# A change to a kernel

A Trainium2 kernel in raw Bass. Each change is traced through the code before it is run; then its result is given, and at the end why.

## The inputs

From the reference program:

~~~python
D_MODEL = 1024
BATCH = 1
SEQ = 1024
DEPTH = 1
HEAD_DIM = 64
D_ATTN = D_MODEL // 2
N_HEADS = D_ATTN // HEAD_DIM
DILATED_GROUPS = ((128, 1), (512, 4), (2048, 16))
N_GROUPS = len(DILATED_GROUPS)
N_QKV = 3 * N_GROUPS * N_HEADS * HEAD_DIM
D_HYENA = D_MODEL // 2
HYENA_ORDER = 2
FILTER_EMB = 33
FILTER_WIDTH = 64
DECAY_TARGET = 1e-2
FAST_DECAY_PCT = 0.3
SLOW_DECAY_PCT = 1.5
N_IN = N_QKV + D_ATTN + 3 * D_HYENA + D_HYENA + 2 * D_MODEL
DEEPNORM_ALPHA = (2 * DEPTH) ** 0.25
DEEPNORM_BETA = (8 * DEPTH) ** -0.25
LN_EPS = 1e-5
D_MIX = D_MODEL
SSM_WIDTH = D_MIX // 2
SSM_GROUP = 16
SSM_GROUPS = SSM_WIDTH // SSM_GROUP
SSM_STATE = 64
MLA_HEADS = 4
QK_NOPE = 128
QK_ROPE = 64
QK_DIM = QK_NOPE + QK_ROPE
V_HEAD = 128
MLA_WIDTH = MLA_HEADS * V_HEAD
Q_LORA = 256
KV_LORA = 128
PLE_DIM = 256
ROPE_THETA = 10000.0
Q_BLOCK = 128
RMS_EPS = 1e-6
DT_MIN = 1e-3
DT_MAX = 1e-1
MAX_POS_OFFSET = 4096
DEEPNORM_ALPHA_2 = (2 * DEPTH) ** 0.25
D_IN = sum(IN_SPLITS)
def setup_inputs(seed=0):
    out = dict(first_inputs(seed))
    for name, value in second_inputs(seed + 1).items():
        if name != "x":
            out[name + "_2"] = value
    return out
def setup_inputs(seed=0):
    import zlib
    import numpy as np
    out = dict(_drawn_inputs(seed))
    spreads = {}
    factors = {'b_ada': 4.304,
     'b_in': 5.459,
     'conv_b': 4.704,
     'filt_bias': 3.695,
     'b_out': 8.0,
     'ln_b': 5.656,
     'ln_emb_b_2': 2.901,
     'a_re_2': 64.0,
     'a_im_2': 64.0,
     'log_dt_2': 64.0,
     'b_re_2': 64.0,
     'b_im_2': 64.0,
     'c_re_2': 64.0,
     'c_im_2': 64.0,
     'w_glu_2': 7.655,
     'b_glu_2': 64.0,
     'q_norm_g_2': 8.0,
     'kv_norm_g_2': 8.0,
     'ln_b_2': 2.841}
    for name, (base, spread) in spreads.items():
        noise = np.random.default_rng([zlib.crc32(name.encode()), seed]).standard_normal(out[name].shape)
        drawn = base * np.exp(spread * noise) if base else spread * noise
        out[name] = __import__('jax').numpy.asarray(drawn.astype(out[name].dtype))
    for name, factor in factors.items():
        out[name] = (out[name] * factor).astype(out[name].dtype)
    return out
~~~

## The kernel

This version passes the check below. Parts that the changes do not touch are left out, as marked.

~~~python
import math
from contextlib import ExitStack
from dataclasses import dataclass
from typing import Callable
import numpy as np
import concourse.bass as bass
from concourse import mybir
fp32 = mybir.dt.float32
fp32r = mybir.dt.float32r
i32 = mybir.dt.int32
ALU = mybir.AluOpType
ACT = mybir.ActivationFunctionType
AX = mybir.AxisListType
P = 128
ARENA = 53200
S = 1024
D = 1024
KT = D // P
NT = S // P
HD = 64
CH = 512
N_QKV = 4608
COL_GATTN = N_QKV
COL_HY = COL_GATTN + CH
COL_R = COL_HY + 4 * CH
# ... lines 26 to 52 left out
def shape_constants():
    f32 = np.float32
    out = {"ident": np.eye(P, dtype=f32)}
# ... lines 56 to 63 left out
    out["deltas"] = np.abs(np.linspace(math.log(1e-2) / 1.5, math.log(1e-2) / 0.3, CH, dtype=f32))
# ... lines 65 to 92 left out
        self.A = self.ctx.enter_context(nc.sbuf_tensor("arena", [P, ARENA], fp32))
        self.base = nc.sbuf_base - ARENA * 4
        self.PS = self.ctx.enter_context(nc.psum_tensor("banks", [P, 8, 512], fp32))
# ... lines 96 to 104 left out
    def at(self, off, *dims):
        assert off + int(np.prod(dims)) <= ARENA, (off, dims)
        return self.shaped(self.A[:, off:off + int(np.prod(dims))], dims)
# ... lines 108 to 136 left out
IDENT = 0
COLS1 = 128
COLS2 = COLS1 + 128
MODT = COLS2 + 64
GATE = MODT + 16
MLPC = GATE + 1024
HYC = MLPC + 8
MCOL = HYC + 36
ONE = MCOL + 1
HT = 1408
# ... lines 147 to 151 left out
SLOT = [HT + 8192 + 4096 * i for i in range(8)]
assert SLOT[7] + 4096 == HT_HI
UB = HT_HI + 8192
MERGED, WRING = SLOT[5], SLOT[7]
GAT = SLOT[2]
# ... lines 157 to 161 left out
def reduced_sine_argument(nc, link, out, x, k, quarter=0.0, signal=None):
# ... lines 163 to 174 left out
def front(K):
    nc, io, PS = K.nc, K.io, K.PS
    flat = lambda banks: banks.rearrange("p a b -> p (a b)")
    tile = lambda slot, i, n=1: K.at(SLOT[slot] + CH * i, n * CH)
    def two(a, b):
        (sa, i), (sb, j) = a, b
        first, step = SLOT[sa] + CH * i, SLOT[sb] + CH * j - SLOT[sa] - CH * i
        assert step >= CH and first + 2 * step <= ARENA
        return K.A[:, first:first + 2 * step].rearrange("p (t c) -> p t c", t=2)[:, :, 0:CH]
    both = lambda slot, i: K.at(SLOT[slot] + CH * i, 2, CH)
    ident, cols1, cols2, modT, gate = K.at(IDENT, P), K.at(COLS1, N_COLS1), K.at(COLS2, 64), K.at(MODT, 16), K.at(GATE, D)
    mlpc, hyc, edge, mcol = K.at(MLPC, 4), K.at(HYC, 12), K.at(HYC + 12, 12, 2), K.at(MCOL, 1)
    hT = K.at(HT, KT, S)
    wada = [K.at(place, KT, 512) for place in (SLOT[1], SLOT[2], SLOT[3], SLOT[4], SLOT[1], SLOT[2])]
    mats = K.at(SLOT[0], 8, 512)
# ... lines 190 to 196 stand in the diff
    wf = K.at(o, 3, P); o += 3 * P
    rows = K.at(o, 2, P); o += 2 * P
    stats, mv, rstd, nmr = K.at(o, NT, 12), K.at(o + 96, NT, 2), K.at(o + 112, NT), K.at(o + 120, NT); o += 128
    assert o <= UB
    o = UB
    ub = K.at(o, S); o += S
    w4_late, delta, bias_late, tcol = K.at(o, CH), K.at(o + CH, CH), K.at(o + 2 * CH, CH), K.at(o + 3 * CH, 16)
    w4, bias_rows, h3 = [w4_late, w4_first], [bias_late, bias_first], gate
    z_rows, x1_rows = K.at(SLOT[6], NT, CH), K.at(SLOT[5], NT, CH)
    x2 = K.at(SLOT[1], 4, S)
    ghy = [K.at(UB, S), K.at(UB + S, S), K.at(SLOT[0], S), K.at(SLOT[0] + S, S)]
    w_slots = K.at(WRING, 2, KT * P)
    w_parts = K.w_parts = [(K.part(f"fr_w{j}_hi", WRING + (2 + j) * KT * P, KT * P), K.part(f"fr_w{j}_rest", WRING + j * KT * P, KT * P)) for j in range(2)]
    K.h_parts = [(K.part(f"h{c}_hi", HT_HI + 2 * S * c, 2, S), K.part(f"h{c}_rest", HT + 2 * S * c, 2, S)) for c in range(KT // 2)]
# ... lines 211 to 213 left out
    spilled = nc.dram_tensor("filter_spectra", (2, P, 8 * CH), fp32, kind="Internal").ap()
# ... lines 215 to 220 left out
    def spectrum(order, l):
        if order == 0:
            return K.at(SLOT[1] + 2 * CH * l, 2, CH)
        return K.at(SLOT[2] + 2 * CH * l if l < 4 else SLOT[5] + 2 * CH * (l - 4), 2, CH)
# ... lines 225 to 228 left out
    def inverse_tiles(l):
        slot, i = ((4, 4), (4, 6), (4, 0), (4, 2), (3, 0), (3, 2), (3, 4), (3, 6))[l]
        return K.at(SLOT[slot] + CH * i, 2, CH)
# ... lines 232 to 236 left out
    with ExitStack() as ctx:
# ... lines 238 to 242 left out
        order, rows_tr, rows_ready = s("order"), s("rows_tr"), s("rows_ready")
        fn_mm, fn_arg, fn_sin = s("fn_mm"), s("fn_arg"), s("fn_sin")
        var, std, nmr_ready, norm_a = s("var"), s("std"), s("nmr"), s("norm_a")
        mod_done, mod_taken, col_done, modT_ready, hyc_ready = s("mod_done"), s("mod_taken"), s("col"), s("modT"), s("hyc")
        gate_sum, gate_out = s("gate_sum"), s("gate_out")
        tr_done, xt_taken, hT_ready, h_hi, h_rest = s("tr"), s("xt"), s("hT"), s("h_hi"), s("h_rest")
# ... lines 249 to 255 left out
        def _(sp):
# ... lines 257 to 263 left out
            def load_x(i):
                sp.dma_start(xr[i // 2][:, i % 2 * 2:i % 2 * 2 + 2, :], io["x"][0, 2 * i * P:(2 * i + 2) * P, :].rearrange("(a p) n -> p a n", p=P)).then_inc(x_in[i], 16)
            load_x(0)
            sp.dma_start(ident, io["ident"]).then_inc(row1_in, 16)
# ... lines 268 to 270 left out
            sp.dma_start(wf[0:33, 0, 0:HD], io["filt_w1"][0]).then_inc(small_in, 16)
            sp.dma_start(wf[33:66, 0, HD:P], io["filt_w1"][0]).then_inc(small_in, 16)
            for n, name in ((1, "filt_w2"), (2, "filt_w3")):
                for d in range(2):
                    sp.dma_start(wf[HD * d:HD * d + HD, n, HD * d:HD * d + HD], io[name][0]).then_inc(small_in, 16)
# ... lines 276 to 284 left out
            for q in range(4):
                sp.dma_start(gate_bias[32 * q:32 * q + 32, :], bcast_rows(io["b_ada"][0, 2 * D + 256 * q:2 * D + 256 * q + 256], 32)).then_inc(bias_in, 16)
            def load_filter(a):
                for d in range(2):
                    c0 = a * 1024 + d * CH
                    sp.dma_start(w4[a][HD * d:HD * d + HD, :], io["filt_w4"][0, :, c0:c0 + CH]).then_inc(filt_in, 16)
                sp.dma_start(bias_rows[a][0:1, :], io["filt_bias"][0, a:a + 1, :]).then_inc(filt_in, 16)
            load_filter(0)
            sp.wait_ge(fn_arg, 3)
# ... lines 294 to 299 left out
            for q in range(4):
                sp.dma_start(gate_rows[0:1, 256 * q:256 * q + 256], gate_row[32 * q:32 * q + 1, :]).then_inc(gate_out, 16)
# ... lines 302 to 313 left out
            sp.dma_start(K.at(SLOT[2], 8 * CH), spilled[0]).then_inc(h1_in, 16)
# ... lines 315 to 317 left out
            sp.dma_start(K.at(SLOT[5], 8 * CH), spilled[1]).then_inc(h1_in, 16)
# ... lines 319 to 326 left out
            sp.dma_start(K.branches[1], K.at(SLOT[1], 4 * S)).then_inc(K.yhy_out, 16)
# ... lines 328 to 333 left out
        def _(pool):
# ... lines 335 to 349 left out
            nc.gpsimd.tensor_tensor(gate_row, gate_row, gate_bias, ALU.add).then_inc(gate_sum, 1)
            for T in range(2, 5):
                rest(T)
            for n in range(2):
                pool.wait_ge(hs_ready, 4 * (n + 1))
                pool.dma_start(spilled[n], K.at(SLOT[1 + n], 8 * CH)).then_inc(spill_out, 16)
# ... lines 356 to 358 left out
        def _(pe):
# ... lines 360 to 363 left out
                elif g:
                    pe.wait_ge(groups[g - 1][0], groups[g - 1][1] + 7 + i)
            def network(layer):
                if layer:
# ... lines 368 to 377 stand in the diff
                if stage == 0 and n == 0:
                    pe.wait_ge(fn_sin, 3)
                    pe.wait_ge(xt_taken, 16)
                    pe.wait_ge(filt_in, 16 * 6)
# ... lines 382 to 394 left out
                if t == 0:
                    last = nc.tensor.matmul(banks[:, 0, :], ident[0:1, :], bias_rows[a][0:1, :], start=False, stop=True)
                last.then_inc(f_mm, 1)
            def modulation(pair):
# ... lines 399 to 402 left out
                for k in range(KT):
                    for q in range(4):
                        last = nc.tensor.matmul(PS[32 * q:32 * q + 32, 2, 0:256], cond[:, k, :], wada[2 * pair + q // 2][:, k, q % 2 * 256:q % 2 * 256 + 256],
                                                start=(k == 0), stop=(k == KT - 1))
                last.then_inc(mod_done, 1)
            def x_columns(first, last_one):
                h = first // 8
                pe.wait_ge(norm_a, 4 * (h + 1))
                for n in range(first, last_one):
# ... lines 412 to 418 stand in the diff
                pe.wait_ge(mat_in[l], 16 * loads)
                pe.wait_ge(ready, done // 8 * 3 + LEAF_STEP[l])
                bank_free(g, l)
                ins = leaf_inputs(l, base, first)
# ... lines 423 to 443 left out
            def to_rows(T):
                pe.wait_ge(conv_done, T + 1)
                for i in range(NT):
                    last = nc.tensor.transpose(PS[:, 2 * (T % 2) + i // 4, i % 4 * P:(i % 4 + 1) * P], ub[:, i * P:(i + 1) * P], ident)
                last.then_inc(t_done, 1)
            def project(T, halves=(0, 1), rows=()):
                rows = dict(rows)
# ... lines 451 to 457 stand in the diff
                        pe.wait_ge(f_ready, 12)
                    if T >= 2:
                        if T - 2 < X2:
                            pe.wait_ge(row_ready, T - 1)
                        elif T - 2 < GHY:
                            pe.wait_ge(conv_done, T - 1)
                        else:
                            pe.wait_ge(p_ready, T - 1)
                for h in halves:
                    for k in range(KT):
                        if T == 0 and k % 2 == 0:
                            pe.wait_ge(h_rest, 4 * h + k // 2 + 1)
                        if h == 1 and k == 4 and 1 <= T <= X2:
                            to_rows(T - 1)
                        last = split_product(nc, PS[:, 2 * (T % 2) + h, :], tuple(v[:, k * P:(k + 1) * P] for v in w_parts[T % 2]),
                                             tuple(v[:, k % 2, h * 512:(h + 1) * 512] for v in K.h_parts[k // 2]), k == 0, k == KT - 1)
                        if (h, k) in rows:
                            filter_rows(*rows[h, k])
                    last.then_inc(proj_mm, 1)
# ... lines 477 to 483 stand in the diff
            network(0)
            x_columns(0, 3)
            pe.wait_ge(row0_in, 16 * 3)
            nc.tensor.transpose(PS[:, 7, 0:128], rows[:, 0, :], ident).then_inc(rows_tr, 1)
            network(1)
            x_columns(3, 8)
            pe.wait_ge(rows_ready, 1)
            modulation(0)
            x_columns(8, 11)
            network(2)
            modulation(1)
            x_columns(11, 13)
            modulation_columns()
            x_columns(13, 16)
# ... lines 498 to 504 stand in the diff
                forward(1, l, 3, 5, hl_ready, hs_mm, 1)
                if l >= 4:
                    filter_rows(1, l - 4)
            project(4, rows={(0, 2 * n + 1): (1, 4 + n) for n in range(4)})
            for l in range(4):
                forward(3, l, 3, 5, hl_ready, hs_mm, 1)
            project(5, halves=(0,))
            for l in range(4, 8):
                forward(3, l, 3, 5, hl_ready, hs_mm, 1)
            project(5, halves=(1,))
            project(6)
# ... lines 516 to 519 left out
            for T in range(7, GHY + 1):
                project(T)
            for l in range(2):
                forward(6, l, 6, 3, zl_ready, zs_mm, 3)
            project(GHY + 1, halves=(0,))
            for l in range(2, 8):
                forward(6, l, 6, 3, zl_ready, zs_mm, 3)
            project(GHY + 1, halves=(1,))
            for l in range(8):
                inverse(1, l)
            for T in range(GHY + 2, T_ALL):
                project(T)
        @block.scalar
        def _(act):
# ... lines 534 to 546 left out
            def normalise(i):
                nc.scalar.activation(xr[i // 4][:, i % 4, :], xr[i // 4][:, i % 4, :], ACT.Identity, bias=nmr[:, i:i + 1], scale=rstd[:, i:i + 1]).then_inc(norm_a, 1)
            def modulation_rows(pair):
                act.wait_ge(mod_done, pair + 1)
                dst = mod[:, pair * 256:(pair + 1) * 256] if pair < 2 else gate_row
                nc.scalar.copy(dst, PS[:, 2, 0:256]).then_inc(mod_taken, 1)
            def deviations(h):
                act.wait_ge(var, h + 1)
                nc.scalar.activation(rstd[:, 4 * h:4 * h + 4], mv[:, 4 * h:4 * h + 4, 1], ACT.Sqrt).then_inc(std, 1)
                act.wait_ge(nmr_ready, h + 1)
                for i in range(4 * h, 4 * h + 4):
# ... lines 558 to 564 stand in the diff
                for k in range(2 * n - 8, 2 * n - 6):
                    v = hT[:, k, 512:1024]
                    last = nc.scalar.activation(v, v, ACT.Identity, bias=modT[:, k:k + 1], scale=modT[:, 8 + k:9 + k])
                last.then_inc(h1_mod, 1)
            def round_h(n):
# ... lines 570 to 575 left out
                nc.scalar.copy(K.h_parts[c][0][:, :, half], hT[:, 2 * c:2 * c + 2, half]).then_inc(h_hi, 1)
            def take_spectrum(stage, l):
# ... lines 578 to 582 left out
                nc.scalar.copy(K.at(SLOT[1] + 2 * CH * l, 2 * CH), flat(PS[:, 4 + 2 * (l % 2):6 + 2 * (l % 2), :])).then_inc(hs_ready, 1)
            def round_weights(T):
                act.wait_ge(w_in[T % 2], 16 * (T // 2 + 1))
                nc.scalar.copy(w_parts[T % 2][0], w_slots[:, T % 2, :]).then_inc(w_hi, 1)
            def take_rows(T):
# ... lines 588 to 591 left out
                for h in range(2):
                    last = nc.scalar.copy(dst[:, 4 * h:4 * h + 4, c * P:(c + 1) * P], PS[:, 2 * (T % 2) + h, :].rearrange("p (i c) -> p i c", c=P))
                last.then_inc(row_ready, 1)
            def take_projection(T):
# ... lines 596 to 608 left out
                for h in range(2):
                    act.wait_ge(proj_mm, 2 * T + h + 1)
                    half = slice(h * 512, (h + 1) * 512)
                    src = PS[:, 2 * (T % 2) + h, :]
                    if T < GHY:
                        dst = ub if T < X2 else x2[:, T - X2, :]
                        last = nc.scalar.activation(dst[:, half], src, ACT.Identity, bias=hyc[:, T:T + 1], scale=cols1[:, 84 + T:85 + T])
                    elif T < 16:
                        last = nc.scalar.activation(ghy[T - GHY][:, half], src, ACT.Silu, bias=bias)
                    else:
                        t, dst = T - 16, pair_dest[T - 16][:, half]
                        if t in (1, 2, 4, 5, 7, 8):
                            src, dst = src.rearrange("p (n r) -> p r n", r=8), pair_dest[t].rearrange("p (r n) -> p r n", r=8)[:, :, 64 * h:64 * h + 64]
                        last = nc.scalar.activation(dst, src, ACT.Silu if t == 9 else ACT.Identity, bias=bias)
# ... lines 623 to 625 left out
            def take_inverse(a, l):
# ... lines 627 to 629 left out
                src, dst = PS[:, 4 + 2 * (l % 2):6 + 2 * (l % 2), :], inverse_tiles(l)
                if a == 0:
                    nc.scalar.copy(dst, src).then_inc(iv_ready, 1)
                else:
                    for c in range(2):
                        last = nc.scalar.copy(dst.rearrange("p a (c b) -> p c a b", b=P)[:, 2 * c:2 * c + 2],
                                              src[:, c, :].rearrange("p (c a b) -> p c a b", a=2, b=P))
                    last.then_inc(iv_ready, 1)
            def network(layer):
                act.wait_ge(fn_arg, layer + 1)
                nc.scalar.activation(h3 if layer == 2 else hA, hA, ACT.Sin).then_inc(fn_sin, 1)
# ... lines 641 to 652 left out
            network(0)
# ... lines 654 to 658 left out
            network(1)
            modulation_rows(0)
            deviations(1)
            for n in range(8, 11):
                take_columns(n)
            modulation_rows(1)
# ... lines 665 to 671 stand in the diff
                modulate(n + 2)
                round_h(n)
            modulate(7)
# ... lines 675 to 680 stand in the diff
                decays(0, t)
            for T in range(1, 4):
                take_projection(T)
            for l in range(8):
# ... lines 685 to 704 left out
        def _(dve):
            chain = Count(order)
            def link(ins, signal=None):
                signal = signal or chain
                signal.by(ins)
                dve.wait_ge(signal.sem, signal.n)
            arguments, rows_done, taken, products, convolved = Count(fn_arg), Count(f_ready), Count(z_taken), Count(prod), Count(conv_done)
            h_leaves, z_leaves = Count(hl_ready), Count(zl_ready)
            def axpy(out, a, scalar, b, op=ALU.add, signal=None):
                link(nc.vector.scalar_tensor_tensor(out, a, scalar, b, ALU.mult, op), signal)
            def total_and_difference(a, b, signal=None):
                link(nc.vector.tensor_tensor(b, a, b, ALU.add))
# ... lines 717 to 723 stand in the diff
                nc.vector.bn_stats(stats[:, i, 0:6], xr[i // 4][:, i % 4, 0:512])
                link(nc.vector.bn_stats(stats[:, i, 6:12], xr[i // 4][:, i % 4, 512:1024]))
            def variances(h):
                for i in range(4 * h, 4 * h + 4):
# ... lines 728 to 772 left out
            def convolve(T):
                dve.wait_ge(p_ready, T + 1)
                u = ub if T < X2 else x2[:, T - X2, :]
                src = flat(PS[:, 2 * (T % 2):2 * (T % 2) + 2, :])
                tap = lambda j: cols1[:, 72 + 12 * j + T:73 + 12 * j + T]
                link(nc.vector.tensor_tensor(u[:, 0:S:S - 1], u[:, 0:S:S - 1], edge[:, T, :], ALU.add))
                axpy(u[:, 1:S], src[:, 0:S - 1], tap(0), u[:, 1:S])
                axpy(u[:, 0:S - 1], src[:, 1:S], tap(2), u[:, 0:S - 1], ALU.add, convolved)
# ... lines 781 to 830 left out
            def modulate(n):
                for k in range(2 * n, 2 * n + 2):
                    v = hT[:, k, 0:512]
                    ins = nc.vector.tensor_scalar(v, v, modT[:, 8 + k:9 + k], modT[:, k:k + 1], ALU.mult, ALU.add)
                ins.then_inc(hT_ready, 1)
            def rest_of_h(n):
# ... lines 837 to 840 left out
                nc.vector.tensor_tensor(lo[:, :, half], hT[:, 2 * c:2 * c + 2, half], hi[:, :, half].bitcast(fp32), ALU.subtract).then_inc(h_rest, 1)
# ... lines 842 to 846 left out
            ready = Count(rows_ready)
            nc.vector.memset(rows[:, :, :], 0.0)
            nc.vector.memset(wf[:, :, :], 0.0).then_inc(zero_ready, 1)
# ... lines 850 to 853 left out
            nc.vector.tensor_copy(mlpc, PS[:, 7, 191:195])
            link(nc.vector.tensor_copy(cols2, PS[:, 7, 128:192]))
            link(nc.vector.tensor_copy(cond, cols2[:, 39:47].unsqueeze(2).to_broadcast([P, KT, 32])), ready)
            reciprocals(0)
            network(0)
# ... lines 859 to 863 left out
            network(1)
# ... lines 865 to 867 left out
            axpy(edge[:, :, 0], taps[0], -1.0, b_hy, ALU.mult)
            axpy(edge[:, :, 1], taps[2], -1.0, b_hy, ALU.mult)
            link(nc.vector.tensor_tensor(hyc, taps[1], b_hy, ALU.mult))
            link(nc.vector.tensor_tensor(hyc, hyc, cols1[:, 108:120], ALU.add))
# ... lines 872 to 882 stand in the diff
            for n in range(1, 4):
                modulate(n)
                rest_of_h(n - 1)
            for n in range(3, 8):
# ... lines 887 to 892 stand in the diff
                if t % 2:
                    fold_filter(t - 1, 2)
                if t == 5:
                    fold_again(0)
# ... lines 897 to 945 left out
            for c in range(4):
                blocks = lambda v: v.rearrange("p (a b) -> p a b", b=P)
                yc = K.at(SLOT[6], 8, CH)[:, :, c * P:(c + 1) * P]
                dve.wait_ge(p_ready, GHY + c + 1)
                link(nc.vector.tensor_tensor(blocks(x2[:, c, :]), yc, blocks(x2[:, c, :]), ALU.mult))
# ... lines 951 to 972 left out
def dilated_attention(K):
    nc, io, PS = K.nc, K.io, K.PS
# ... lines 975 to 1002 left out
    hT, cols1, ident = K.at(HT, KT, S), K.at(COLS1, N_COLS1), K.at(IDENT, P)
# ... lines 1004 to 1015 left out
    flat = lambda banks: banks.rearrange("p a b -> p (a b)")
# ... lines 1017 to 1039 left out
        rows = [("v", j + 1, n) for n in range(4)] if j + 1 < pairs else []
# ... lines 1041 to 1045 left out
    with ExitStack() as ctx:
# ... lines 1047 to 1121 left out
        def _(pe):
            def project(n, between=()):
                T, h = n // 2, n % 2
                between = dict(between)
                if T > TILES:
                    pe.wait_ge(w_rest, turn("w", T))
                if n >= halves + 2:
                    pe.wait_ge(proj_ready, n - halves - 1)
                for k in range(KT):
                    if k in between:
                        value_rows(*between[k])
                    last = split_product(nc, PS[:, 6 + h, :], tuple(v[:, k * P:(k + 1) * P] for v in w_parts[T % 2]),
                                         tuple(v[:, k % 2, h * 512:(h + 1) * 512] for v in K.h_parts[k // 2]), k == 0, k == KT - 1)
                last.then_inc(proj_mm, 1)
            def value_rows(j, n):
# ... lines 1137 to 1140 left out
                for i, v in enumerate(V_JOBS[n]):
                    g, first = V_TILES[v]
                    last = nc.tensor.transpose(PS[:, 2 + i // 4, i % 4 * P:(i % 4 + 1) * P], vT[g][:, first:first + P], ident)
# ... lines 1144 to 1164 left out
            def prob_transposes(j, u):
                pe.wait_ge(exp_done, UNITS * j + u + 1)
                pe.wait_ge(t_taken, unit_job(j, u))
                for h in range(2):
                    for b in range(len(unit_blocks(u))):
                        last = nc.tensor.transpose(PS[:, 2 + h, b * P:(b + 1) * P], sb[:, h, b * P:(b + 1) * P], ident)
                last.then_inc(t_done, 1)
            def values(j, u):
# ... lines 1173 to 1179 left out
                blocks = unit_blocks(u)
                for b, v in enumerate(blocks):
                    for h in range(2):
                        last = nc.tensor.matmul(PS[64 * h:64 * h + 64, bank, c0:c0 + P], vrows[:, v, h * HD:(h + 1) * HD], pt[:, h, b * P:(b + 1) * P],
                                                start=(b == 0), stop=(b == len(blocks) - 1))
                last.then_inc(pv_done, 1)
            def weight_rows(j):
                pe.wait_ge(wts_ready, j + 1)
                pe.wait_ge(o_ready, 4 * (j + 1))
                for i in range(NT):
                    last = nc.tensor.transpose(PS[0:36, 4 + i // 4, i % 4 * P:(i % 4 + 1) * P], wts[:, i, :], ident)
# ... lines 1191 to 1200 left out
            for j in range(pairs):
                more = fillers(j)
                rows = [(j + 1, n) for n in range(len(V_JOBS))] if j + 1 < pairs else []
                for u in range(UNITS):
                    scores(j, u)
                    for n in more[u:u + 1]:
                        project(n, [(2, (0, 1)), (4, (0, 2)), (6, (0, 3))] if j == 0 and u == 0 else ())
# ... lines 1208 to 1210 left out
                for n in more[16:17]:
                    project(n)
                values(j, UNITS - 1)
                for n in more[17:18]:
                    project(n, zip((4,), rows[0:1]))
                weight_rows(j)
                for n in more[18:19]:
                    project(n, zip((3,), rows[1:2]))
                weights_over_heads(j)
                for n in more[19:20]:
                    project(n, zip((5, 7), rows[2:4]))
# ... lines 1222 to 1232 left out
            for n in range(2 * (QKV + 10), 2 * (QKV + 12)):
                project(n)
# ... lines 1235 to 1237 left out
            for n in range(2 * (QKV + 12), 2 * (QKV + 16)):
                project(n)
# ... lines 1240 to 1242 left out
        def _(act):
            def round_weights(T):
                act.wait_ge(w_in[T % 2], 16 * ((T - TILES - 1) // 2 + 1))
                nc.scalar.copy(w_parts[T % 2][0], w_slots[:, T % 2, :]).then_inc(w_hi, 1)
            def round_branch_weights(m):
# ... lines 1248 to 1250 left out
                nc.scalar.copy(wy_parts[m % 2][0], wy_slots[:, m % 2, :]).then_inc(w_hi, 1)
            def take_projection(n):
# ... lines 1253 to 1262 left out
                src, dst = PS[:, 6 + h, :], dest(T)[:, h * 512:(h + 1) * 512]
                if by_residue(T):
                    src, dst = src.rearrange("p (n r) -> p r n", r=8), dest(T).rearrange("p (r n) -> p r n", r=8)[:, :, 64 * h:64 * h + 64]
                func = ACT.Sigmoid if T >= QKV + 9 else ACT.Silu if t == 9 and T < QKV else ACT.Identity
                nc.scalar.activation(dst, src, func, bias=cols1[:, c:c + 1]).then_inc(proj_ready, 1)
# ... lines 1268 to 1277 left out
            def take_output(j, q):
                act.wait_ge(pv_done, UNITS * j + 4 * q + 4)
                nc.scalar.copy(oT[:, 1 - q // 2, q % 2 * 512:(q % 2 + 1) * 512], PS[:, 4 + q % 2, :]).then_inc(o_ready, 1)
            round_weights(TILES + 1)
            act.wait_ge(K.yhy_out, 16)
            for j in range(pairs):
# ... lines 1284 to 1302 left out
                if j == 0:
                    act.wait_ge(sel_in, 32)
                    nc.scalar.copy(sel[0:36, :, :], sel_raw[0:36, :, :]).then_inc(sel_ready, 1)
                    act.wait_ge(sel_ready, 1)
                nc.scalar.copy(wrow[0:36, :], flat(PS[0:36, 4:6, :])).then_inc(wrow_hi, 1)
                for n in more[18:20]:
                    take_projection(n)
            def round_branch(raw, parts, c):
                nc.scalar.copy(parts[c][0], raw[c]).then_inc(y_hi, 1)
# ... lines 1312 to 1358 left out
        def _(dve):
            chain = Count(order)
            diff, weighed, outputs = Count(comb_d), Count(wts_ready), Count(y_ready)
            def link(ins, signal=chain):
                signal.by(ins)
                dve.wait_ge(signal.sem, signal.n)
# ... lines 1365 to 1389 left out
            def take_value_rows(j, n):
                tiles = V_JOBS[n]
                dve.wait_ge(t_done, v_job(j, n) + 1)
                nc.vector.tensor_copy(vrows[:, tiles[0]:tiles[-1] + 1, :].rearrange("p a b -> p (a b)"),
                                      flat(PS[:, 2:4, :])[:, 0:P * len(tiles)]).then_inc(t_taken, 1)
# ... lines 1395 to 1402 left out
            for j in range(pairs):
# ... lines 1404 to 1435 left out
                nc.vector.tensor_tensor(wrow[32:36, :], flat(PS[32:36, 4:6, :]), wrow[32:36, :].bitcast(fp32), ALU.subtract).then_inc(wrow_ready, 1)
# ... lines 1437 to 1439 left out
                link(nc.vector.tensor_tensor(near, near, flat(PS[:, 0:2, :]), ALU.mult))
                nc.vector.tensor_tensor(far, far, in_order(flat(PS[:, 2:4, :])), ALU.mult).then_inc(t_taken, 1)
# ... lines 1442 to 1479 left out
        self.nc, self.dve, self.link, self.stat, self.var, self.std = nc, dve, link, stat, var_signal, std_sem
# ... lines 1481 to 1495 left out
def output_and_states(K):
    nc, io, PS = K.nc, K.io, K.PS
# ... lines 1498 to 1501 left out
    gate, merged, ident, cols2 = K.at(GATE, D), K.at(MERGED, KT, S), K.at(IDENT, P), K.at(COLS2, 64)
# ... lines 1503 to 1506 left out
    yg = K.at(S5T, TC, CH)
# ... lines 1508 to 1512 left out
    wxs, Ksb = K.at(S5U, KT, CH), K.at(S5G, 2, 16, P)
# ... lines 1514 to 1518 left out
    braw, dskip = K.at(S5B + 1568, 2, 16, 16), K.at(S5B + 2080, CH)
    o = S5S
    ldt = K.at(STEPS, 32)
    names = ("dt", "arg", "magarg", "kk", "mag", "rho", "den", "nr", "kre", "kim", "ta", "tb", "abre", "abim", "arg2")
# ... lines 1523 to 1528 left out
    are, aim = cols2[:, 0:16], cols2[:, 16:32]
    wlat, lat, squares, ss = K.at(LATW, KT, 448), K.at(LAT, NT, 448), K.at(LATS + 16, 384), K.at(LATS, NT, 2)
    K.x2_rows = nc.dram_tensor("x2_rows", (P, NT * D), fp32, kind="Internal").ap()
    over_c = lambda a: a.unsqueeze(2).to_broadcast([P, 16, 16])
    y_bank = [2, 3, 4, 5, 6, 7, 2, 3]
    with ExitStack() as ctx:
# ... lines 1535 to 1551 left out
        def _(sp):
# ... lines 1553 to 1570 left out
            sp.dma_start(wxs, io["w_in_2"][0, :, 0:CH].rearrange("(k p) n -> p k n", p=P)).then_inc(wxs_in, 16)
# ... lines 1572 to 1578 left out
            sp.dma_start(wlat, io["w_in_2"][0, :, 2 * CH:2 * CH + 448].rearrange("(k p) n -> p k n", p=P)).then_inc(lat_in, 16)
# ... lines 1580 to 1585 left out
        def _(pe):
# ... lines 1587 to 1596 left out
            def to_columns(r):
                pe.wait_ge(row_ready, r + 1)
                for g in range(2):
# ... lines 1600 to 1602 left out
                    for i in range(4):
                        k = 4 * g + i
                        last = nc.tensor.transpose(PS[:, 4 + n % 4, i * P:(i + 1) * P], x2r[:, r, k * P:(k + 1) * P], ident)
# ... lines 1606 to 1628 left out
            for n in range(2):
                for q in range(4):
                    last = nc.tensor.transpose(PS[:, 6 + n, q * P:(q + 1) * P], craw[:, n, q, :], ident)
# ... lines 1632 to 1636 left out
            for n in range(8):
                q, g2 = n // 2, n % 2
                for i in range(4):
                    g = 2 * (4 * q + i) + g2
                    last = nc.tensor.transpose(PS[:, n, i * P:(i + 1) * P], xs[:, g, :, :], ident)
                last.then_inc(u_tr, 1)
            pe.wait_ge(wt_ready, 1)
            for n in range(8):
                pe.wait_ge(u_ready, n + 1)
                q, ri = n // 2, n % 2
                for i in range(4):
                    last = nc.tensor.transpose(PS[:, n, i * P:(i + 1) * P], (WTr, WTi)[ri][:, 4 * q + i, :, :], ident)
# ... lines 1649 to 1703 left out
        def _(act):
            def take_columns(r):
                for g in range(2):
                    n = 2 * r + g
                    act.wait_ge(tr, n + 1)
                    nc.scalar.copy(x2T[:, 4 * g:4 * g + 4, r:S:8], PS[:, 4 + n % 4, :].rearrange("p (a b) -> p a b", b=P)).then_inc(tr_taken, 1)
# ... lines 1710 to 1712 left out
            def take_inputs(t):
                act.wait_ge(xs_mm, t + 1)
                nc.scalar.copy(xs[:, :, t, :], PS[:, t % 6, :].rearrange("p (g c) -> p g c", c=16)).then_inc(xs_ready, 1)
# ... lines 1716 to 1735 left out
            for n in range(8):
# ... lines 1737 to 1739 left out
                nc.scalar.copy(U[:, n % 2, 4 * (n // 2):4 * (n // 2) + 4, :], PS[:, n, :].rearrange("p (a b) -> p a b", b=P)).then_inc(u_ready, 1)
            for n in range(8):
                act.wait_ge(w_tr, n + 1)
                nc.scalar.copy(W[:, 4 * (n // 2):4 * (n // 2) + 4, n % 2, :], PS[:, n, :].rearrange("p (a b) -> p a b", b=P)).then_inc(w_ready, 1)
            for n in range(8):
                act.wait_ge(k_mm, n + 1)
                nc.scalar.copy(Ksb[0:16, n % 2, 4 * (n // 2):4 * (n // 2) + 4, :], PS[0:16, n, :].rearrange("p (a b) -> p a b", b=P)).then_inc(k_ready, 1)
            act.wait_ge(rows_out, 16 * NT)
            for i in range(NT):
# ... lines 1749 to 1753 left out
                nc.scalar.copy(lat[:, i, :], PS[:, i % 2, 0:448]).then_inc(lat_ready, 1)
# ... lines 1755 to 1770 left out
        def _(dve):
            chain = Count(order)
            def link(ins, signal=chain):
                signal.by(ins)
                dve.wait_ge(signal.sem, signal.n)
# ... lines 1776 to 1787 left out
            def poles():
# ... lines 1789 to 1795 left out
                for n, (src, quarter) in enumerate(((v["arg"], 0.0), (v["arg"], 0.25), (v["arg2"], 0.0), (v["arg2"], 0.25))):
                    reduced_sine_argument(nc, link, args[:, n, :], src, v["kk"], quarter)
# ... lines 1798 to 1836 left out
            def take_rows(r):
                dve.wait_ge(mm, r + 1)
                src = PS[:, 2 * (r % 2):2 * (r % 2) + 2, :].rearrange("p a b -> p (a b)")
# ... lines 1840 to 1865 left out
            for ri in range(2):
                src = PS[:, 6 + ri, :].rearrange("p (j g c) -> p j g c", g=2, c=16)
# ... lines 1868 to 1924 left out
            for n in range(8):
# ... lines 1926 to 1931 left out
                for i in range(4):
                    g = 2 * (4 * q + i) + g2
                    dst = xs[:, g, :, :]
                    src = PS[:, y_bank[n], i * P:(i + 1) * P].rearrange("p (t c) -> p t c", c=16)
# ... lines 1936 to 1940 left out
YG, YGT, YST, GMT, SECW = 28032, 32128, 36224, 40320, 44416
# ... lines 1942 to 1953 left out
def project_second(K, gelu_done, y_ready, lat_ready):
    nc, io, PS = K.nc, K.io, K.PS
    ident, cols2, x2T = K.at(IDENT, P), K.at(COLS2, 64), K.at(X2T, KT, S)
    cqT, ckvT, kr_parts = K.at(CQT, 2, S), K.at(CKVT, S), K.part("key_rope", KRT, S)
    K.kr_parts = kr_parts
# ... lines 1959 to 1968 left out
    ang, kk = K.at(YG + 1024, NT, 32), K.at(YG + 1280, NT, 32)
# ... lines 1970 to 1986 left out
    rows_ready, l_tr, l_taken, sig_used = s("rows"), s("l_tr"), s("l_taken"), s("sig_used")
# ... lines 1988 to 2011 left out
    def products(pe):
        def project(n):
            T, h = n // 2, n % 2
            pe.wait_ge(w_rest, T + 1)
            if n >= 2:
                pe.wait_ge(proj_ready, n - 1)
            for k in range(KT):
                if n == 0:
                    pe.wait_ge(x_rest, k + 1)
                last = split_product(nc, PS[:, 4 + h, :], tuple(v[:, k * P:(k + 1) * P] for v in w_split[w_at(T)]),
                                     tuple(v[:, h * 512:(h + 1) * 512] for v in x_parts[k]), k == 0, k == KT - 1)
            last.then_inc(proj_mm, 1)
# ... lines 2024 to 2038 left out
        nc.tensor.transpose(PS[:, 7, 0:NT], posf[0:NT, :], ident[0:NT, 0:NT]).then_inc(pos_tr, 1)
# ... lines 2040 to 2051 left out
        pe.wait_ge(rows_ready, 1)
        for n in range(8):
# ... lines 2054 to 2056 left out
            for i in range(4):
                src = lat[:, 4 * h + i, c * P:(c + 1) * P] if c < 3 else kr2[:, 4 * h + i, :]
                last = nc.tensor.transpose(PS[:, n % 4, i * P:(i + 1) * P], src, ident)
            last.then_inc(l_tr, 1)
    def round_columns(k):
        nc.scalar.copy(x_parts[k][0], x2T[:, k, :]).then_inc(x_hi, 1)
    def round_weights(act, T):
        act.wait_ge(w_in[T % 2], 16 * (T // 2 + 1))
        nc.scalar.copy(w_split[w_at(T)][0], w_raw[w_at(T)]).then_inc(w_hi, 1)
    def evictions(act):
# ... lines 2067 to 2076 left out
        for n in range(8):
# ... lines 2078 to 2080 left out
            nc.scalar.copy(dst, PS[:, y_tr_bank[n], :].rearrange("p (a b) -> p a b", b=P)).then_inc(y_taken, 1)
# ... lines 2082 to 2089 left out
        for n in range(8):
# ... lines 2091 to 2094 left out
            nc.scalar.activation(sg[:, n % 2, :], PS[:, 6 + h, :], ACT.Sigmoid, bias=cols2[:, 32 + c:33 + c]).then_inc(glu_sig, 1)
# ... lines 2096 to 2109 left out
        def link(ins, signal=chain):
            signal.by(ins)
            dve.wait_ge(signal.sem, signal.n)
# ... lines 2113 to 2155 left out
def latent_attention(K):
    nc, io, PS = K.nc, K.io, K.PS
    ident = K.at(IDENT, P)
# ... lines 2159 to 2175 left out
    K.y_raw = [K.at(place, 2, S) for place in (YST, YST + 2 * S, YMT, YMT + 2 * S)]
    K.o_raw = [K.at(X2R + 2 * D * i, 2, D) for i in range(4)]
    K.y_parts = [(K.part(f"so_y{i}_hi", y_places[i], 2, S), K.part(f"so_y{i}_rest", place, 2, S))
                 for i, place in enumerate((YST, YST + 2 * S, YMT, YMT + 2 * S))]
    K.o_parts = [(K.part(f"so_o{i}_hi", X2T + 2 * D * i, 2, D), K.part(f"so_o{i}_rest", X2R + 2 * D * i, 2, D)) for i in range(4)]
# ... lines 2181 to 2206 left out
    with ExitStack() as ctx:
# ... lines 2208 to 2233 left out
        def _(pe):
# ... lines 2235 to 2281 left out
            def transposes(g):
# ... lines 2283 to 2285 left out
                for b in range(b0, b1):
                    src = sb[:, which % 2, b * P:(b + 1) * P] if kind == "p" else orow[:, b, :]
# ... lines 2288 to 2318 left out
        def _(act):
            for i in range(NT):
                act.wait_ge(v_mm, i + 1)
                nc.scalar.copy(vr[:, i, :], PS[:, i % 4, :]).then_inc(v_ready, 1)
            def round_up(g):
                _, h, n, _ = t_jobs[g]
                act.wait_ge(t_done, g + 1)
                nc.scalar.copy(up_parts(h, n)[0], PS[:, 4 + g % 2, :]).then_inc(up_hi, 1)
            for g in range(UPS):
                round_up(g)
            for step in range(len(units) + 2):
# ... lines 2330 to 2349 left out
                if LAST + 1 <= step < LAST + 5:
                    i, j = divmod(step - LAST - 1, 2)
                    raw, (hi, _) = (K.o_raw[i], K.o_parts[i]) if j else (K.y_raw[i], K.y_parts[i])
                    nc.scalar.copy(hi, raw).then_inc(mix_hi, 1)
        @block.vector
        def _(dve):
            chain = Count(order)
            def link(ins, signal=chain):
                signal.by(ins)
                dve.wait_ge(signal.sem, signal.n)
# ... lines 2360 to 2383 left out
            def take(g, dst, gate=None):
                dve.wait_ge(t_done, g + 1)
                src = PS[:, 4 + g % 2, 0:dst.shape[1]]
                if gate is None:
                    nc.vector.tensor_copy(dst, src).then_inc(t_taken, 1)
                else:
                    nc.vector.tensor_tensor(dst, src, gate, ALU.mult).then_inc(t_taken, 1)
            for step in range(len(units) + 2):
                if step < len(units):
# ... lines 2393 to 2397 left out
                    src = PS[:, 2 * (step % 2):2 * (step % 2) + 2, :].rearrange("p a b -> p (a b)")[:, 0:n]
# ... lines 2399 to 2417 left out
def second_output(K):
    nc, io, PS = K.nc, K.io, K.PS
    ident = K.at(IDENT, P)
# ... lines 2421 to 2432 left out
    flat = lambda banks: banks.rearrange("p a b -> p (a b)")
    with ExitStack() as ctx:
# ... lines 2435 to 2516 left out
        def _(act):
            for i in range(2, 4):
                nc.scalar.copy(y_parts[i][0], K.y_raw[i]).then_inc(hi_ready, 1)
                nc.scalar.copy(o_parts[i][0], K.o_raw[i]).then_inc(hi_ready, 1)
            def round_columns(r):
                act.wait_ge(ut, r + 1)
                nc.scalar.copy(u_parts[r % 2][0], flat(PS[:, 2 * (r % 2):2 * (r % 2) + 2, :])).then_inc(u_hi, 1)
            act.wait_ge(mix, NT)
            for k in range(KT):
# ... lines 2526 to 2528 left out
                nc.scalar.copy(g_parts[k][0], wpg[k]).then_inc(g_hi, 1)
            round_columns(1)
            for n in range(4):
                act.wait_ge(p_tr, n + 1)
                nc.scalar.copy(pT[:, n // 2, 4 * (n % 2):4 * (n % 2) + 4, :], PS[:, 6 + n % 2, :].rearrange("p (a b) -> p a b", b=P)).then_inc(p_taken, 1)
            for r in range(NT):
# ... lines 2535 to 2537 left out
                nc.scalar.activation(sg[:, r % 2, :], flat(PS[:, 4:6, :]), ACT.Sigmoid).then_inc(sig, 1)
# ... lines 2539 to 2543 left out
        def _(dve):
            chain = Count(order)
            def link(ins, signal=chain):
                signal.by(ins)
                dve.wait_ge(signal.sem, signal.n)
# ... lines 2549 to 2558 left out
            def rest_of_columns(r):
                hi, lo = u_parts[r % 2]
                dve.wait_ge(u_hi, r + 1)
                nc.vector.tensor_tensor(lo, flat(PS[:, 2 * (r % 2):2 * (r % 2) + 2, :]), hi.bitcast(fp32), ALU.subtract).then_inc(u_rest, 1)
# ... lines 2563 to 2579 left out
    K = Kernel(nc, io)
# ... lines 2581 to 2607 left out
~~~

## The check

Each version is built for the chip and then run in the instruction-level simulator with its race detector on. The run must end, and the outputs must be finite and agree with the reference within bounds. A version can fail by a data race, a semaphore race, a deadlock, NaN or inf, wrong values, a read of memory that it has not written, or a refusal by the build. The simulator fills memory that was never written with NaN and refuses most reads of bytes that still belong to an earlier tile.

## Change 1, to the kernel above

~~~diff
--- before.py
+++ after.py
@@ -190,7 +190,7 @@
     posT, hA, kk = (K.at(SLOT[5] + S * n, S) for n in range(3))
     xr = [K.at(SLOT[6], 4, D), K.at(SLOT[0], 4, D)]
     late = K.at(SLOT[5] + 4 * CH, 2, 2, CH)
-    gate_row, gate_bias, cond = K.at(SLOT[5] + 4 * CH, 256), K.at(SLOT[5] + 6 * CH, 256), K.at(SLOT[5] + 6 * CH + 256, KT, 32)
+    gate_row, gate_bias, cond = K.at(SLOT[5] + 7 * CH, 256), K.at(SLOT[5] + 6 * CH, 256), K.at(SLOT[5] + 6 * CH + 256, KT, 32)
     o = HT_HI
     mod = K.at(o, CH); o += CH
     w4_first, bias_first = K.at(SLOT[5], CH), K.at(SLOT[5] + CH, CH)
@@ -368,10 +368,12 @@
                     pe.wait_ge(fn_sin, layer)
                 else:
                     pe.wait_ge(small_in, 16 * 7)
+                if layer == 2:
+                    pe.wait_ge(rows_ready, 2)
                 n = 66 if layer == 0 else P
                 src = posT if layer == 0 else hA
                 for h in range(2):
-                    last = nc.tensor.matmul(PS[:, h, :], wf[0:n, layer, :], src[0:n, h * 512:(h + 1) * 512], start=True, stop=True)
+                    last = nc.tensor.matmul(PS[:, (6 if layer == 2 else 0) + h, :], wf[0:n, layer, :], src[0:n, h * 512:(h + 1) * 512], start=True, stop=True)
                 last.then_inc(fn_mm, 1)
             def filter_rows(stage, n):
                 t, a, banks = ROW_ORDER[stage][n], 1 - stage, row_banks(stage, n)
@@ -412,7 +414,7 @@
                     if n >= 3:
                         pe.wait_ge(xt_taken, n - 2)
                     for i in range(4):
-                        last = nc.tensor.transpose(PS[:, 4 + n % 3, i * P:(i + 1) * P], xr[h][:, i, n % 8 * P:(n % 8 + 1) * P], ident)
+                        last = nc.tensor.transpose(PS[:, 3 + n % 3, i * P:(i + 1) * P], xr[h][:, i, n % 8 * P:(n % 8 + 1) * P], ident)
                     last.then_inc(tr_done, 1)
             def forward(g, l, base, first, ready, mm, loads):
                 done = groups[g][1]
@@ -451,7 +453,7 @@
                 if 0 in halves:
                     pe.wait_ge(w_rest, T + 1)
                     if T == 0:
-                        pe.wait_ge(fn_arg, 3)
+                        pe.wait_ge(fn_arg, 2)
                     if T == 1:
                         pe.wait_ge(mod_taken, 3)
                     if T == 4:
@@ -477,7 +479,7 @@
             def modulation_columns():
                 pe.wait_ge(mod_taken, 2)
                 for c in range(4):
-                    last = nc.tensor.matmul(PS[:, 3, 4 * c:4 * c + 4], mod[:, c * P:(c + 1) * P], ident[:, 0:P:32], start=True, stop=True)
+                    last = nc.tensor.matmul(PS[:, 2, 256 + 4 * c:260 + 4 * c], mod[:, c * P:(c + 1) * P], ident[:, 0:P:32], start=True, stop=True)
                 last.then_inc(col_done, 1)
             pe.wait_ge(row1_in, 16 * 16)
             nc.tensor.transpose(PS[:, 7, 128:256], rows[:, 1, :], ident).then_inc(rows_tr, 1)
@@ -498,7 +500,7 @@
             project(0, halves=(0,))
             modulation(2)
             project(0, halves=(1,))
-            project(1, rows={(n // 4, n % 4 * 2 + 1): (0, n) for n in range(NT)})
+            project(1, rows={(1, n): (0, n) for n in range(NT)})
             project(2)
             project(3)
             for l in range(8):
@@ -558,7 +560,7 @@
                     normalise(i)
             def take_columns(n):
                 act.wait_ge(tr_done, n + 1)
-                nc.scalar.copy(hT[:, n % 8, n // 8 * 512:(n // 8 + 1) * 512], PS[:, 4 + n % 3, :]).then_inc(xt_taken, 1)
+                nc.scalar.copy(hT[:, n % 8, n // 8 * 512:(n // 8 + 1) * 512], PS[:, 3 + n % 3, :]).then_inc(xt_taken, 1)
             def modulate(n):
                 act.wait_ge(modT_ready, 1)
                 act.wait_ge(xt_taken, 16)
@@ -665,7 +667,6 @@
             for n in range(11, 16):
                 take_columns(n)
             round_weights(1)
-            network(2)
             round_h(0)
             round_h(1)
             for n in range(2, 5):
@@ -675,6 +676,7 @@
             for n in range(5, 8):
                 round_h(n)
             modulation_rows(2)
+            network(2)
             decays(0, 0)
             take_projection(0)
             for t in range(1, NT):
@@ -717,7 +719,7 @@
                 axpy(a, a, 2.0, b, ALU.subtract, signal)
             def network(layer):
                 dve.wait_ge(fn_mm, layer + 1)
-                link(nc.vector.tensor_scalar(kk, flat(PS[:, 0:2, :]), mlpc[:, layer:layer + 1], mlpc[:, 3:4], ALU.add, ALU.mult))
+                link(nc.vector.tensor_scalar(kk, flat(PS[:, 6:8, :] if layer == 2 else PS[:, 0:2, :]), mlpc[:, layer:layer + 1], mlpc[:, 3:4], ALU.add, ALU.mult))
                 reduced_sine_argument(nc, link, hA, kk, posT, signal=arguments)
             def statistics(i):
                 dve.wait_ge(x_in[i // 2], 16)
@@ -872,11 +874,10 @@
             link(nc.vector.tensor_tensor(hyc, hyc, edge[:, :, 0], ALU.subtract))
             link(nc.vector.tensor_tensor(hyc, hyc, edge[:, :, 1], ALU.subtract), Count(hyc_ready))
             link(nc.vector.tensor_scalar(mcol, ident[:, 0:1], 1.0, None, ALU.subtract))
-            network(2)
             dve.wait_ge(col_done, 1)
             for p in range(2):
                 blocks = lambda v: v[:, 8 * p:8 * p + 8].rearrange("p (q j) -> p j q", j=2)
-                link(nc.vector.tensor_tensor(blocks(modT), PS[:, 3, 8 * p:8 * p + 8].rearrange("p (j q) -> p j q", q=4), blocks(cols2[:, 47:63]), ALU.add))
+                link(nc.vector.tensor_tensor(blocks(modT), PS[:, 2, 256 + 8 * p:264 + 8 * p].rearrange("p (j q) -> p j q", q=4), blocks(cols2[:, 47:63]), ALU.add))
             link(nc.vector.tensor_scalar(modT[:, 8:16], modT[:, 8:16], 1.0, None, ALU.add), Count(modT_ready))
             dve.wait_ge(xt_taken, 8)
             modulate(0)
@@ -887,6 +888,7 @@
                 rest_of_h(n)
                 if n == 5:
                     rest_of_weights(1)
+            network(2)
             convolve(0)
             for t in range(NT):
                 filter_rows(0, t)
~~~

### Trace

**Step 1, the hunks in order.**
- `gate_row` moves from SLOT[5]+2048 to SLOT[5]+3584, 256 words.
- PE `network(2)` gains `pe.wait_ge(rows_ready, 2)` and writes banks 6 and 7 in place of 0 and 1.
- `x_columns` goes from banks 4, 5, 6 to banks 3, 4, 5.
- `project(0)` waits `fn_arg` 2 in place of 3.
- `modulation_columns` writes bank 2, columns 256..271, in place of bank 3.
- The stage 0 filter rows in `project(1)` all sit in half 1, at k = 0..7.
- ACT `take_columns` reads banks 3..5.
- ACT `network(2)` moves behind `modulation_rows(2)`.
- DVE `network` reads banks 6:8 for layer 2. DVE `network(2)` moves behind the `rest_of_h` loop and in front of `convolve(0)`. The modT sums read bank 2.

**Step 2, SBUF around `gate_row`.** Inside SLOT[5], posT holds 0..1023, hA 1024..2047, kk 2048..3071, gate_bias 3072..3327, and cond 3328..3583 (8*32 = 256). The new `gate_row` holds 3584..3839, and the slot ends at 4096. Does the late `network(2)` damage it? DVE writes kk at 2048..3071, the old home of `gate_row`, which is now free. With the old address the late kk write would have hit it, so the move belongs with the delay. Another named overlap is `late`, 2048..4095, which covered the old place as well as the new. Its write is in left-out lines, so which wait guards each half is not visible. The `gate_out` transfers stand on SP behind `sp.wait_ge(fn_arg, 3)`.

**Step 3, posT and hA held longer.** `reduced_sine_argument(nc, link, hA, kk, posT, ...)` uses posT as scratch, and w4_first and bias_first lie on posT. SP runs `load_filter(0)`, which fills w4_late at UB+1024, and then `sp.wait_ge(fn_arg, 3)`. The second filter load has to come after that wait, since PE needs `filt_in` at 96 and the other three transfers are not printed before it. DVE raises `fn_arg` to 3 at the last sine step, when scratch use is over. DVE writes hA only after `fn_mm` 3, when PE has read it.

**Step 4, wf under the rounded h.** The high parts start at HT_HI, and from there on lie mod (0..511), wf (512..895), rows (896..1151) and stats with mv, rstd and nmr (1152..1279). Layer 2 of wf is at 768..895. ACT `round_h(0)` used to follow ACT `network(2)`, which proved that PE had read wf. Is that protection lost? `round_h(0)` takes hT columns that DVE `modulate(0)` produced, and `modulate` raises `hT_ready`. The wait inside `round_h` is in left-out lines, but it must cover that data.

DVE reaches `modulate(0)` after `dve.wait_ge(col_done, 1)`. PE raises `col_done` on the last matmul of `modulation_columns()`, which follows `network(2)` and `modulation(1)` on PE. The Trainium skill, on TensorE, says matmuls start and complete in program order. So `col_done` = 1 implies that wf was read. The same chain covers mod. Half 1 of h_parts[0], which really lands on 512..1023, is rounded later still.

**Step 5, banks 6 and 7.** Earlier users are the row transposes into bank 7, columns 128:256 and 0:128. DVE reads them into mlpc, cols2 and, in left-out lines, probably cols1. Does `rows_ready` reach 2? The printed increment is cond's `link(..., ready)`. PE waits for 1 before `modulation(0)`, the first user of cond. `ready` is kept as a named Count, while single uses are written inline as in `Count(hyc_ready)`. That points to a second link in lines 859 to 867, but the line is not shown. If it stands before or after DVE `network(1)`, its inputs are the second transpose and `fn_mm` 2, both issued by PE before `network(2)`. No cycle arises.

Bank 6 has no other early user now, because `3 + n % 3` gives only 3, 4 and 5. After `network(2)` writes 6 and 7, PE runs modulation in bank 2, columns in 3..5, `project(0)` in 0 and 1, and half 0 of `project(1)` in bank 2. Filter row 0 waits `fn_sin` 3, which follows `fn_arg` 3 and thus the DVE read of 6:8. `row_banks` is left out, but whatever it names among 4..7 is free by then: 4 and 5 through `xt_taken` 16, and 6 and 7 through `fn_sin` 3.

**Step 6, banks 3..5 in `x_columns`.** For n = 0, 1, 2 the banks are 3, 4, 5 with no wait. For n = 3, bank 3 again waits `xt_taken` 1, which is copy 0. For n = 9, bank 3 waits 7, which is copy 6. For n = 15, bank 3 waits 13, which is copy 12. ACT reads the same index. `project(1)` half 1 writes bank 3: is copy 15 finished? `project(0)` half 1 waited `h_rest` up to 8, and those values depend on ACT rounding after `modulate`, which waits `xt_taken` 16. Ordered.

**Step 7, bank 2 shared.** `modulation_columns` waits `mod_taken` 2, so ACT has read both earlier pairs. Its four starts clear the bank's bits, but no group is open there: `modulation(1)` is complete. Columns 256..271 lie outside 0:256. DVE then reads them in bank 2. Can PE `modulation(2)` write bank 2 meanwhile? It follows `project(0, halves=(0,))`, which waits `h_rest` 1..4. `h_rest` 1 comes from DVE after `modulate(0)`, and the linked modT sums come before that. So the read is over and no collision is possible. Bank 2's next writer, `project(1)`, also waits `mod_taken` 3. Slices check: c = 3 gives 268:272, and p = 1 reads 264:272.

**Step 8, banks 0 and 1.** `network(1)` is their last network user, and its DVE read is linked before `fn_arg` 2. `project(0)` waits for just that.

**Step 9, deadlock.** DVE `network(2)` needs `fn_mm` 3, `h_rest` work to n = 7, and `rest_of_weights(1)`. These need ACT `round_h(7)` and `round_weights(1)`, both ahead of ACT `network(2)`. ACT `modulation_rows(2)` needs PE `modulation(2)`, which needs `h_rest` 4. That is met without `fn_arg` 3. PE `project(0)` half 1 needs `h_rest` 8, also before it.

PE `project(1)` half 1 needs `fn_sin` 3: ACT gives it once DVE gives `fn_arg` 3. At k = 4, `to_rows(0)` needs `conv_done` 1, from DVE `convolve(0)`, which needs `p_ready` 1 and `proj_mm` 2. Both precede. Filter rows 0..3 are issued before it, and DVE takes them after `convolve(0)`, which does not wait on PE's present place.

The remaining question is SP. If the load behind `w_in[1]` were issued after `sp.wait_ge(fn_arg, 3)`, the DVE `rest_of_weights(1)` would close a cycle. That load's place is left out. Its slot in SLOT[7] is free from the start, so nothing ties it to `fn_arg`. A late load of wada pair 2 would delay `modulation(2)`, which `fn_arg` 3 does not need.

**Step 10, operands.** The new DVE read has one PSUM input of 1024 fp32 with scalars in SBUF. Each matmul stays in one bank with 512 columns. All are legal.

**Step 11, weighing.** No printed line yields a fault. The riskiest new access is the bank 2 read of modT beside `modulation(2)`, closed by `pe.wait_ge(h_rest, 4 * h + k // 2 + 1)`. The remaining doubt lies in unseen lines: the second `rows_ready` increment, the load order on SP, and the guard on `late`. The forecast is a pass.

Verdict before the run: it passes the check (chance of passing: 80 in 100).

### Result

The version passed the check. It also gave the right result on a Trainium2 chip.

## Why change 1 passed

A near version failed with a data race:

~~~text
RaceCondition: Single-core race (core 0)
WRITE(arena) without proper synchronization with prior op WRITE(arena) which is DVE instruction #79, but this WRITE is only synchronized with DVE instructions through #73.
[cut]
~~~

From that version to this one:

~~~diff
--- before.py
+++ after.py
@@ -191,5 +191,5 @@
     xr = [K.at(SLOT[6], 4, D), K.at(SLOT[0], 4, D)]
     late = K.at(SLOT[5] + 4 * CH, 2, 2, CH)
-    gate_row, gate_bias, cond = K.at(SLOT[5] + 4 * CH, 256), K.at(SLOT[5] + 6 * CH, 256), K.at(SLOT[5] + 6 * CH + 256, KT, 32)
+    gate_row, gate_bias, cond = K.at(SLOT[5] + 7 * CH, 256), K.at(SLOT[5] + 6 * CH, 256), K.at(SLOT[5] + 6 * CH + 256, KT, 32)
     o = HT_HI
     mod = K.at(o, CH); o += CH
~~~

The easiest thing to break was `gate_row`. It is written by ACT `modulation_rows(2)`, then used by the Pool add and the SP transfers. The change puts DVE `network(2)` after the `rest_of_h` loop, so its first write, to `kk`, falls in the same period.

`kk` covers SLOT[5]+2048..3071. The old `gate_row`, at `SLOT[5] + 4 * CH`, covered 2048..2303, inside `kk`. Nothing printed orders the DVE write against the ACT copy. ACT waits `mod_done` 3, whose PE matmuls need only `h_rest` up to 4, while DVE goes on to n = 7 and then to `network(2)`. Before the change DVE `network(2)` preceded `modulate(0)`. The rounded h and `h_rest` come after that, and they protected the old address.

The near version differs only in this address. Its message reports an arena write ordered with DVE only through #73 against the write of DVE #79. The message does not name the second instruction; likely it is the ACT copy into `gate_row` and #79 is a `kk` write of `network(2)`.

With `SLOT[5] + 7 * CH` the buffer is 3584..3839, past `kk`, `gate_bias` (3072..3327) and `cond` (3328..3583). The deciding rule comes from the code and the message: overlapping writes of two engines need an ordering wait or separate addresses. The passing version also gave the right result on the chip.

The trace in hindsight. Step 2 decided it: it places `kk` at 2048..3071 and says that "With the old address the late kk write would have hit it". It does not trace that the two writes are unordered, which is what the near version's message shows. Step 11 ranks the bank 2 read as riskiest, while the near run points to `gate_row`. Steps 2, 3, 4, 5 and 9 rested in part on left-out lines: the guard on `late`, the second filter load, the wait inside `round_h`, the second `rows_ready` increment and `row_banks`, and the SP load order. The pass settles these for the simulator, and the chip result shows no harm in that run.

To carry over. When a step of one engine is moved later past another engine's work, list every scratch buffer it writes and check which overlapping buffers were protected only by the old order; each needs a wait or its own address.
